# A change to a kernel

A Trainium2 kernel in raw Bass. Each change is traced through the code before it is run; then its result is given, and at the end why.

## The inputs

From the reference program:

~~~python
D_MODEL = 2048
BATCH = 1
SEQ = 128
DEPTH = 1
DEC_BATCH = 1
DEC_SEQ = 512
PAST_LEN = 128
GRID_W = 64
N_HEADS = 12
HEAD_DIM = 128
D_ATTN = N_HEADS * HEAD_DIM
D_SSM = 512
SSM_GROUP = 16
N_GROUPS = D_SSM // SSM_GROUP
STATE_DIM = 64
D_MIX = D_ATTN + D_SSM
D_IN = 3 * D_ATTN + D_SSM
WIN_H = 8
WIN_W = 16
Q_COL_BLOCK = 16
K_COL_BLOCK = 32
N_COL_BLOCKS = GRID_W // Q_COL_BLOCK
CTX_Q_BLOCK = 128
N_EXPERTS = 16
EXPERT_FF = 1024
CAPACITY_FACTOR = 2
EPS = 1e-6
NEG_INF = -1e30
kernel_name = "hymba_natten_s5_ec_diffusion_step"
~~~

The reference program's inputs, by name, type and shape:

~~~text
x_prompt: float32 [1, 128, 2048]
x_sample: float32 [1, 512, 2048]
cache_k: float32 [1, 1, 128, 12, 128]
cache_v: float32 [1, 1, 128, 12, 128]
state_ssm_re: float32 [1, 1, 2, 32, 64]
state_ssm_im: float32 [1, 1, 2, 32, 64]
c: float32 [1, 2048]
c_ctx: float32 [2048]
w_ada: float32 [1, 2048, 12288]
b_ada: float32 [1, 12288]
norm1_g: float32 [1, 2048]
norm2_g: float32 [1, 2048]
w_in: float32 [1, 2048, 5120]
q_norm_g: float32 [1, 128]
k_norm_g: float32 [1, 128]
rel_pos_bias: float32 [1, 12, 15, 31]
ssm_a_re: float32 [1, 2, 32, 64]
ssm_a_im: float32 [1, 2, 32, 64]
ssm_log_dt: float32 [1, 2, 32]
ssm_b_re: float32 [1, 2, 32, 64, 16]
ssm_b_im: float32 [1, 2, 32, 64, 16]
ssm_c_re: float32 [1, 2, 32, 16, 64]
ssm_c_im: float32 [1, 2, 32, 16, 64]
ssm_d: float32 [1, 512]
w_glu: float32 [1, 512, 512]
b_glu: float32 [1, 512]
w_out: float32 [1, 2048, 2048]
w_router: float32 [1, 2048, 16]
w_expert_gate: float32 [1, 16, 2048, 1024]
w_expert_up: float32 [1, 16, 2048, 1024]
w_expert_down: float32 [1, 16, 1024, 2048]
~~~

## The kernel

This version passes the check below. Parts that the changes do not touch are left out, as marked.

~~~python
from contextlib import ExitStack, contextmanager
import math
import numpy as np
import concourse.bass as bass
from concourse import mybir
F32 = mybir.dt.float32
U32 = mybir.dt.uint32
ALU = mybir.AluOpType
ACT = mybir.ActivationFunctionType
AX = mybir.AxisListType.X
P = 128
D = 2048
KT = D // P
N_CTX = 128
N_LAT = 512
TOK = N_CTX + N_LAT
TT = TOK // P
GRID_W = 64
ROWS = N_LAT // GRID_W
HEADS = 12
HD = 128
D_ATTN = HEADS * HD
D_SSM = 512
STATE = 64
SSM_C = 16
MIX_T = (D_ATTN + D_SSM) // P
CHUNKS_M = D_SSM // P
QS = 4
EXPERTS = 16
FF = 1024
CAP_L = 2 * N_LAT // EXPERTS
CAP_C = 2 * N_CTX // EXPERTS
SLOTS = CAP_L + CAP_C
EPS = 1e-6
NEG = -1e30
RPB_W = 31
RPB_H = 15
SPAN = 7 * RPB_W + 32 + 16
RPB_PAD = 16
SEG = 32
NSEG = N_LAT // SEG
BANK = 512
ADA_MIX = 2 * D // BANK
assert ADA_MIX // 2 == TT - 1, "a tile of x after every two pieces"
ADA_LATE = 4 * D // (8 * CHUNKS_M)
KEY_START = [0, 64, 192, 256]
VARIANT = [0, 1, 1, 2]
BIAS_OFF = [16, 8, 0]
START = 12
RING_SLOTS = 8
class Chain:
    def __init__(self, eng, sem):
        self.eng, self.sem, self.base, self.k = eng, sem, 0, 0
    def mark(self, ins):
        ins.then_inc(self.sem, 1)
        self.k += 1
    def wait(self):
        self.eng.wait_ge(self.sem, self.base + self.k)
    def link(self, ins):
        self.mark(ins)
        self.wait()
    @contextmanager
    def body(self, i, per):
        start, self.base, self.k = self.base + self.k, self.base + self.k + i * per, 0
        yield
        assert self.k == per, (self.k, per)
        self.base, self.k = start, 0
    def passed(self, n):
        self.base = self.base + n
def trunk_step(nc, t, out):
    ctx = ExitStack()
    with ctx:
        def sb(name, shape, dt=F32):
            return ctx.enter_context(nc.sbuf_tensor(name, shape, dt))
        free = []
        def sem(name):
            return ctx.enter_context(nc.semaphore(name))
        def free_sem(name, start=START):
            s = sem(name)
            free.append((s, start))
            return s
        def apart(eng):
            eng.sem_inc(s_steps, 1)
        mod_d = nc.dram_tensor("mod_rows", (2, 6 * D), F32, kind="Internal").ap()
        h2_d = nc.dram_tensor("h2_rows", (TOK, D), F32, kind="Internal").ap()
        PS = ctx.enter_context(nc.psum_tensor("PS", [P, 8 * BANK], F32))
        def bank(b, n=BANK, at=0):
            return PS[:, b * BANK + at:b * BANK + at + n]
        consts = sb("consts", [P, 352])
# ... lines 90 to 111 left out
        def at(start):
            used[0] = start
        def take(n, parts=P):
            a = used[0]
            used[0] += n
            assert used[0] <= 31880, used[0]
            return work[0:parts, a:a + n]
# ... lines 119 to 121 left out
        BT = take(2048).rearrange("p (m d c l) -> p m (d c l)", m=4, d=2, c=2)
        CT = take(3072).rearrange("p (m d c l) -> p m d c l", m=4, d=2, c=3)
# ... lines 124 to 208 left out
        RING = RING_SLOTS
        w_ring = [work[:, i * 4096:(i + 1) * 4096] for i in range(RING - 1)] + [hT_[:, 6144:6144 + 4096]]
# ... lines 211 to 213 left out
        xsT = [hT_[:, i * 1280:(i + 1) * 1280].rearrange("p (k s) -> p k s", k=KT) for i in range(2)]
        act_g = hT_[:, 2560:2560 + 8 * SLOTS]
        actT = [hT_[:, 3200 + i * 640:3840 + i * 640].rearrange("p (k s) -> p k s", k=8) for i in range(2)]
# ... lines 217 to 323 left out
        s_gate2 = sem("s_gate2")
        s_w = [sem(f"s_w{i}") for i in range(RING)]
        s_row = sem("s_row")
        s_row_to = sem("s_row_to")
        s_gath = [sem(f"s_gath{i}") for i in range(2)]
        s_xsT = sem("s_xsT")
        s_xsev = sem("s_xsev")
        s_used = free_sem("s_used")
        s_sg = sem("s_sg")
        s_hh = free_sem("s_hh")
        s_ye = free_sem("s_ye")
        s_scat = sem("s_scat")
        s_added = free_sem("s_added")
        s_cload = sem("s_cload")
        s_xss = sem("s_xss")
        s_finm = free_sem("s_finm")
        s_fin = sem("s_fin")
        s_dve = sem("s_dve")
        s_pool = sem("s_pool")
        s_biased = sem("s_biased")
        s_rsum = sem("s_rsum")
        s_rstd = sem("s_rstd")
        s_h2m = sem("s_h2m")
        y_out, new_k, new_v, st_re, st_im = (out[n] for n in ("y", "new_k", "new_v", "st_re", "st_im"))
        w_in_v = t["w_in"].rearrange("(k p) n -> p k n", p=P)
        w_ada_v = t["w_ada"].rearrange("(k p) n -> p k n", p=P)
        w_out_v = t["w_out"].rearrange("(k p) n -> p k n", p=P)
        w_gate_v = t["w_gate"].rearrange("e (k p) n -> p e k n", p=P)
        w_up_v = t["w_up"].rearrange("e (k p) n -> p e k n", p=P)
        w_down_v = t["w_down"].rearrange("e (k p) n -> p e k n", p=P)
        def done_gate_up(e):
            return 8 if isinstance(e, int) and e == 0 else 12 * e + 4
        def windows(a):
            if a == 4:
                return [(64, TT - 1, 0, P)]
            first = KEY_START[a]
            if first % P == 0:
                local = [(64, first // P, 0, P), (64 + P, first // P + 1, 0, P)]
            else:
                return [(0, first // P, 64, P), (P, first // P + 1, 0, P), (64 + 256, None, 0, P),
                        (2 * P, first // P + 2, 0, 64)]
            return local + [(64 + 256, None, 0, P)]
        def more_heads(g):
            return not isinstance(g, int) or g < HEADS - 1
        def heads_in_turn(eng, step):
            step(0, 0, 0, None)
            with eng.Fori(0, HEADS // 2 - 1) as i:
                step(2 * i + 1, 1, i, 2 * i)
                step(2 * i + 2, 0, i + 1, 2 * i + 1)
            step(HEADS - 1, 1, HEADS // 2 - 1, HEADS - 2)
            step(None, 0, None, HEADS - 1)
        block = ctx.enter_context(nc.Block())
        @block.sync
        def _(sp):
            for s, n in free:
                sp.sem_inc(s, n)
            sp.dma_start(consts[:, :], t["consts"]).then_inc(s_const, 16)
            with sp.Fori(0, ADA_MIX // 2) as i:
                for s in range(2):
                    n = 2 * i + s
                    sp.wait_ge(s_ada_mm, START + n - 1)
                    apart(sp)
                    sp.wait_ge(s_mod, START + n - 1)
                    apart(sp)
                    sp.dma_start(w_ada_ring[s], w_ada_v[:, :, bass.ds(n * BANK, BANK)]).then_inc(s_ada[s], 16)
                    sp.dma_start(b_ada_ring[s], t["b_ada"][:, bass.ds(n * BANK, BANK)].to_broadcast([2, BANK]))\
                        .then_inc(s_ada[s], 16)
            for s in range(2):
# ... lines 392 to 397 left out
            sp.wait_ge(s_tab, 1)
            with sp.Fori(0, CHUNKS_M) as m:
                sp.wait_ge(s_u, START + m)
                apart(sp)
# ... lines 402 to 410 left out
            def head_weights(h, s):
                for j in range(3):
                    sp.dma_start(w_qkv[s][:, :, j, :], w_in_v[:, :, bass.ds(h * P + j * D_ATTN, P)])\
                        .then_inc(s_wqkv[s], 16)
            def head_cache(h, s):
                sp.dma_start(kc_in[s], t["cache_k"][:, bass.ds(h * P, P)]).then_inc(s_cache[s], 16)
                sp.dma_start(vc[s], t["cache_v"][:, bass.ds(h * P, P)]).then_inc(s_cache[s], 16)
# ... lines 418 to 427 left out
            head_cache(1, 1)
            with sp.Fori(1, HEADS // 2) as i:
                for s in range(2):
                    h = 2 * i + s
# ... lines 432 to 444 left out
            for n in range(4):
                s = n % 2
                if n >= 2:
                    sp.wait_ge(s_omm, START + 5 * (n - 1))
                sp.dma_start(w_out_ring[s], w_out_v[:, :, n * BANK:(n + 1) * BANK]).then_inc(s_wout[s], 16)
                if n == 0:
                    sp.dma_start(x1, t["x"].rearrange("(t p) d -> p t d", p=P)).then_inc(s_xre, 16)
                if n >= 2:
                    sp.wait_ge(s_x1, START + 5 * (n - 1))
                for c in range(2):
                    sp.dma_start(gate1[s][:, c, :], mod_d[1 - c:2 - c, 2 * D + n * BANK:2 * D + (n + 1) * BANK]
                                 .to_broadcast([P, BANK])).then_inc(s_g1[s], 16)
            sp.wait_ge(s_pv, START + 5 * HEADS)
            sp.wait_ge(s_o, START + 5 * HEADS)
            for s in range(2):
                sp.wait_ge(s_kvout[s], 32 + 32 * (HEADS // 2))
            for dst, part in ((scale2, 4), (shift2, 3)):
                for c in range(2):
                    sp.dma_start(dst[:, c, :], mod_d[1 - c:2 - c, part * D:(part + 1) * D].to_broadcast([P, D]))\
                        .then_inc(s_n2load, 16)
            sp.dma_start(norm2, t["norm2"].to_broadcast([P, D])).then_inc(s_n2load, 16)
            sp.dma_start(w_r, t["w_router"].rearrange("(k p) e -> p k e", p=P)).then_inc(s_n2load, 16)
            def piece(e, j, r):
                dst = w_ring[r % RING]
                if j < 8:
                    src = (w_gate_v, w_up_v)[j % 2][:, bass.ds(e, 1), 4 * (j // 2):4 * (j // 2) + 4, :]
                    dst = dst.rearrange("p (k n) -> p k n", k=4)
                else:
                    src = w_down_v[:, bass.ds(e, 1), 2 * (j - 8):2 * (j - 8) + 2, :]
                    dst = dst.rearrange("p (k n) -> p k n", k=2)
                sp.dma_start(dst, src.rearrange("p e k n -> p (e k) n")).then_inc(s_w[r % RING], 16)
            sp.wait_ge(s_omm, START + 5 * 4)
            for j in range(4):
                piece(0, j, j)
            sp.wait_ge(s_x1, START + 5 * 4)
            sp.wait_ge(s_h2, TT)
            piece(0, 4, 4)
            piece(0, 5, 5)
            sp.wait_ge(s_slot, 1)
            piece(0, 6, 6)
            sp.wait_ge(s_x1out, 16 * TT)
            piece(0, 7, 7)
            def next_piece(e, j, r, before):
                sp.wait_ge(s_used, START + before + r - RING + 1)
                apart(sp)
                piece(e, j, r)
            with sp.Fori(0, EXPERTS // 2 - 1) as i:
                for s in range(2):
                    for j in range(8):
                        next_piece(2 * i + 1 + s, j, 8 + 12 * s + j, 24 * i)
                    for j in range(8, 12):
                        next_piece(2 * i + s, j, 8 + 12 * s + j, 24 * i)
            last = 24 * (EXPERTS // 2 - 1)
            for j in range(8):
                next_piece(EXPERTS - 1, j, 8 + j, last)
            for j in range(8, 12):
                next_piece(EXPERTS - 2, j, 8 + j, last)
            for j in range(8, 12):
                next_piece(EXPERTS - 1, j, 12 + j, last)
            sp.wait_ge(s_scat, 16 * EXPERTS)
        @block.scalar
        def _(act):
            act.dma_start(x_in, t["x"][0:P, :]).then_inc(s_x, 16)
            act.dma_start(crow, t["c_rows"]).then_inc(s_small, 16)
            for name, r, n in (("b_glu", 0, 4), ("ssm_d", 4, 4), ("norm1", 8, 16), ("q_norm", 24, 1), ("k_norm", 25, 1)):
                act.dma_start(prow[r:r + n, :], t[name]).then_inc(s_small, 16)
            act.dma_start(ldt, t["log_dt"]).then_inc(s_rows, 16)
            for dst, name in ((r_are, "a_re"), (r_aim, "a_im"), (r_h0r, "h0_re"), (r_h0i, "h0_im")):
                act.dma_start(dst, t[name]).then_inc(s_rows, 16)
            act.wait_ge(s_bzero, 2)
            for c, name in enumerate(("b_re", "b_im")):
                v = bexp[:, c, :].rearrange("p (t g e) -> p t g e", t=32, g=2)
                for g in range(2):
                    src = t[name].rearrange("(r g) p c -> g p r c", g=2)[g]
                    act.dma_start(v[64 * g:64 * g + 64, :, g, :], src).then_inc(s_bload, 16)
            for c, name in enumerate(("c_re", "c_im")):
                v = cexp[:, c, :].rearrange("p (t l) -> p t l", t=8)
                for q in range(QS):
                    for g in range(2):
                        src = t[name].rearrange("(m q g) c p -> q g c m p", q=QS, g=2)[q, g]
                        row = 32 * q + 16 * g
                        act.dma_start(v[row:row + 16, :, 64 * g:64 * g + 64], src).then_inc(s_cload, 16)
            act.wait_ge(s_pt, 1)
            act.wait_ge(s_pcol, 1)
            act.activation(cT[:, :], bank(0, 32, 32), ACT.Silu).then_inc(s_ct, 1)
            act.wait_ge(s_rows, 80)
            act.activation(r_tmp[0][:, 0:2], ldt, ACT.Exp).then_inc(s_ract, 1)
# ... lines 532 to 536 left out
            def x_sums(i):
                act.wait_ge(s_x, 16 * (i + 1))
                act.wait_ge(s_xt, START + 4 * i)
                act.activation(x_n, x_in, ACT.Square, accum_out=small[:, 0:1]).then_inc(s_xsum, 1)
                act.wait_ge(s_xsum, i + 1)
                act.wait_ge(s_eps, 1)
                act.activation(small[:, 1:2], small[:, 0:1], ACT.Sqrt, bias=eps[:, :], scale=1 / D).then_inc(s_xss, 1)
            def x_turned(i):
                for b in range(4):
                    act.wait_ge(s_xt, START + 4 * i + b + 1)
                    act.activation(hT[:, 4 * b:4 * b + 4, bass.ds(i * P, P)], bank(4 + b).rearrange("p (k t) -> p k t", k=4),
                                   ACT.Copy).then_inc(s_xev, 1)
            x_sums(0)
            x_turned(0)
            with act.Fori(0, ADA_MIX // 2) as i:
                act.wait_ge(s_xn, START + i + 1)
                act.dma_start(x_in, t["x"][bass.ds(i * P + P, P), :]).then_inc(s_x, 16)
                x_sums(i + 1)
                for s in range(2):
                    act.wait_ge(s_mod, START + 2 * i + s + 1)
                    act.dma_start(mod_d[:, bass.ds((2 * i + s) * BANK, BANK)], mod_ring[s]).then_inc(s_modout[s], 16)
                x_turned(i + 1)
            for n in range(4):
# ... lines 560 to 572 left out
            act.wait_ge(s_xev, START + 4 * TT)
            for k in range(KT):
                act.activation(hT[:, k, N_LAT:TOK], hT[:, k, N_LAT:TOK], ACT.Identity, bias=shift1[:, k:k + 1],
                               scale=scale1[:, k:k + 1]).then_inc(s_hctx, 1)
            def context_phases(m, j):
                act.wait_ge(s_table, 8 * m + j + 1)
                act.activation(rot[j % 3][:, :, N_LAT:TOK], rot[j % 3][:, :, 0:N_CTX], ACT.Copy).then_inc(s_rot, 1)
            act.wait_ge(s_tab, 1)
            with act.Fori(0, CHUNKS_M) as m:
                act.wait_ge(s_y, START + 8 * m)
                act.wait_ge(s_back, START + 8 * m)
# ... lines 584 to 588 left out
                for dst, src in ((E2m, E2), (E1m, E1)):
                    src = src.rearrange("p c (d m q) s -> p (c d) m (q s)", d=2, m=4)[:, :, bass.ds(m, 1), :]
                    one.append((dst.rearrange("p c d q s -> p (c d) (q s)"), src.rearrange("p a m n -> p a (m n)")))
                for n, which in enumerate((0, 5, 6)):
                    src = lanev[:, which, :].rearrange("p (d m q) -> p d m q", d=2, m=4)[:, :, bass.ds(m, 1), :]
                    one.append((lanem[:, n], src.rearrange("p d m q -> p d (m q)")))
# ... lines 595 to 627 left out
            def slot(g, gs, k):
                if g is None:
                    return
                if k < 5:
                    n, b = 5 * g + k, (gs + k) % 2
                    act.wait_ge(s_mx, START + n + 1)
                    act.wait_ge(s_pT, START + n - 1)
                    w = 3 * P if k < 4 else P
                    act.activation(probs[b][:, 64:64 + w], bank(6, w), ACT.Exp, bias=small[:, 2 + b:3 + b],
                                   accum_out=small[:, 4 + b:5 + b]).then_inc(s_ex, 1)
                if 1 <= k < 6:
# ... lines 639 to 642 left out
                    if w == 4 * P:
                        act.activation(probsT_half[64:P, 0:P], bank(7, P)[64:P, :], ACT.Copy)
                        act.activation(probsT_half[0:64, P:2 * P], bank(7, P, 3 * P)[0:64, :], ACT.Copy)
                        act.activation(probsT[:, 0:2 * P], bank(7, 2 * P, P), ACT.Copy).then_inc(s_pTev, 1)
                    else:
                        act.activation(probsT[:, 0:w], bank(7, w), ACT.Copy).then_inc(s_pTev, 1)
            def root(h, which):
                act.wait_ge(s_ss, START + 2 * h + which + 1)
                act.activation(rstd, bank(4, TOK), ACT.Sqrt, bias=eps[:, :], scale=1 / HD).then_inc(s_root, 1)
            def step(h, s, pair, g):
                gs = 1 - s
                if h is None:
                    for k in range(7):
                        slot(g, gs, k)
                    return
                slot(g, gs, 0)
                slot(g, gs, 1)
# ... lines 660 to 688 left out
            heads_in_turn(act, step)
            with act.Fori(0, 2) as i:
                for s in range(2):
                    n = 2 * i + s
                    for tt in range(TT):
                        act.wait_ge(s_x1, START + 5 * n + tt + 1)
                        act.wait_ge(s_ss2, START + 5 * n + tt)
                        act.activation(junk, x1[:, tt, bass.ds(n * BANK, BANK)], ACT.Square,
                                       accum_out=ssq[:, tt, bass.ds(n, 1)]).then_inc(s_ss2, 1)
            for tt in range(TT):
# ... lines 699 to 704 left out
                for b in range(4):
                    act.wait_ge(s_h2T, 4 * tt + b + 1)
                    if tt >= 2:
                        act.wait_ge(s_logit, tt - 1)
                    act.activation(h2T[tt % 2][:, 4 * b:4 * b + 4, :], bank(b).rearrange("p (k t) -> p k t", k=4), ACT.Copy)\
                        .then_inc(s_h2Tev, 1)
                act.wait_ge(s_nmx, tt + 1)
                act.activation(aff[:, tt, :], bank(4 + tt % 2, 16), ACT.Exp, bias=stat[:, tt, 2:3],
                               accum_out=stat[:, tt, 3:4]).then_inc(s_eaff, 1)
            act.wait_ge(s_h2out[0], 48)
            act.wait_ge(s_h2out[1], 32)
            act.wait_ge(s_logit, TT)
            act.dma_start(gate2[0:CAP_L, :], mod_d[1:2, 5 * D:6 * D].to_broadcast([CAP_L, D])).then_inc(s_gate2, 16)
            act.dma_start(gate2[CAP_L:SLOTS, :], mod_d[0:1, 5 * D:6 * D].to_broadcast([CAP_C, D])).then_inc(s_gate2, 16)
            def tokens_out(e, s):
                for b in range(4):
                    act.wait_ge(s_xsT, 4 * e + b + 1)
                    act.activation(xsT[s][:, 4 * b:4 * b + 4, :].rearrange("p k s -> p (k s)"),
                                   bank(7, 4 * SLOTS), ACT.Copy).then_inc(s_xsev, 1)
            def hidden(e):
                act.wait_ge(s_used, START + done_gate_up(e))
                act.wait_ge(s_hh, START + 2 * e)
                act.activation(act_g[:, 0:6 * SLOTS], bank(0, 6 * SLOTS), ACT.Silu).then_inc(s_sg, 1)
                act.activation(act_g[:, 6 * SLOTS:8 * SLOTS], bank(1, 2 * SLOTS), ACT.Silu).then_inc(s_sg, 1)
            act.wait_ge(s_x1out, 16 * TT)
            tokens_out(0, 0)
            hidden(0)
            tokens_out(1, 1)
            with act.Fori(0, EXPERTS // 2 - 1) as i:
                for s in range(2):
                    hidden(2 * i + 1 + s)
                    tokens_out(2 * i + 2 + s, s)
            hidden(EXPERTS - 1)
        @block.tensor
        def _(pe):
            def turn(dst, src, parts=P):
                return pe.transpose(dst, src, ident[0:parts, 0:parts])
            pe.wait_ge(s_const, 16)
            pe.wait_ge(s_small, 96)
            turn(bank(0, 26), prow, 26)
            turn(bank(0, 32, 32), crow, 32).then_inc(s_pt, 1)
            pe.wait_ge(s_rows, 80)
            pe.wait_ge(s_rdve, 3)
            for n, src in enumerate((r_tmp[2], r_tmp[7], r_tmp[6], r_tmp[10], r_tmp[11], r_h0r, r_h0i)):
                last = turn(bank(1, 32, 32 * n), src, 32)
            last.then_inc(s_lane, 1)
            def turn_x(i):
                pe.wait_ge(s_xn, START + i + 1)
                pe.wait_ge(s_xev, START + 4 * i)
                for b in range(4):
                    for k in range(4):
                        last = turn(bank(4 + b, P, k * P), x_n[:, (4 * b + k) * P:(4 * b + k + 1) * P])
                    last.then_inc(s_xt, 1)
            turn_x(0)
            pe.wait_ge(s_ct, 1)
            with pe.Fori(0, ADA_MIX // 2) as i:
                for s in range(2):
                    pe.wait_ge(s_ada[s], 32 * (i + 1))
                    pe.wait_ge(s_mod, START + 2 * i + s - 1)
                    for k in range(KT):
                        last = pe.matmul(bank(2 + s)[0:2, :], cTv[:, :, k], w_ada_ring[s][:, k, :],
                                         start=(k == 0), stop=(k == KT - 1))
                    last.then_inc(s_ada_mm, 1)
                turn_x(i + 1)
# ... lines 769 to 786 left out
            def bu(m, j):
                q, d = j // 2, j % 2
                pe.wait_ge(s_rmul, START + 8 * m + j)
                rows = slice(32 * q, 32 * q + 32)
                for c in range(2):
                    for col, n in ((0, N_LAT), (N_LAT, N_CTX)):
                        last = pe.matmul(bank(2 * c, n, col), BTm[rows, d, c, :], uT[rows, d, col:col + n],
                                         start=True, stop=True)
                last.then_inc(s_bu, 1)
            def y(m, j):
                q, d = j // 2, j % 2
                pe.wait_ge(s_back, START + 8 * m + j + 1)
                pe.wait_ge(s_backp, START + 8 * m + j + 1)
                if j == 0:
                    pe.wait_ge(s_yu, START + m)
                for col, n in ((0, N_LAT), (N_LAT, N_CTX)):
                    for x, kind in enumerate((0, 1, 2, 2)):
                        last = pe.matmul(bank(4, n, col)[32 * q:32 * q + 32, :], CTm[:, d, kind, 32 * q:32 * q + 32],
                                         back[:, x, col:col + n], start=(d == 0 and x == 0), stop=(d == 1 and x == 3))
                last.then_inc(s_y, 1)
            def late_rows(m, j):
                pe.wait_ge(s_late[j % 2], 32 * (4 * m + j // 2 + 1))
                pe.wait_ge(s_late_row, START + 8 * m + j - 1)
                dst = bank(6 + j % 2, ADA_LATE)[0:2, :]
                for k in range(KT):
                    pe.matmul(dst, cTv[:, :, k], w_late[j % 2][:, k, :], start=(k == 0), stop=False)
                pe.matmul(dst, ones[0:1, 0:2], b_late[j % 2], start=False, stop=True).then_inc(s_late_mm, 1)
            with pe.Fori(0, CHUNKS_M) as m:
                pe.wait_ge(s_wu, 16 * (m + 1))
                pe.wait_ge(s_uev, START + 2 * m)
                pe.wait_ge(s_late_row, START + 8 * m)
                pe.wait_ge(s_bcev, 8)
                for col, n, ready in ((0, N_LAT, s_hlat), (N_LAT, N_CTX, s_hctx)):
                    for k in range(KT):
                        pe.wait_ge(ready, k + 1)
                        last = pe.matmul(bank(6, n, col), w_u[:, k, :], hT[:, k, col:col + n], start=(k == 0),
                                         stop=(k == KT - 1))
                last.then_inc(s_u, 1)
                pe.wait_ge(s_smcopy, 7 * (m + 1))
# ... lines 826 to 848 left out
            def slot(g, gs, k):
                if g is None:
                    return
                if k < 5:
# ... lines 853 to 859 left out
                    if k < 4:
                        pe.matmul(bank(6, 256), q, kT[gs][:, KEY_START[k]:KEY_START[k] + 256], start=True, stop=True)
                        pe.matmul(bank(6, P, 256), q, kcT[gs], start=True, stop=True).then_inc(s_sc, 1)
                    else:
                        pe.matmul(bank(6, P), q, kT[gs][:, N_LAT:TOK], start=True, stop=True).then_inc(s_sc, 1)
                if 1 <= k < 6:
                    n = 5 * g + k - 1
# ... lines 867 to 893 left out
            def values(h, s, tile):
                if tile == 0:
                    pe.wait_ge(s_qn, h + 1)
                for k in range(KT):
                    last = pe.matmul(bank(2 * s, P, tile * P), hT[:, k, tile * P:(tile + 1) * P], w_qkv[s][:, k, 2, :],
                                     start=(k == 0), stop=(k == KT - 1))
                if tile >= 3:
                    last.then_inc(s_vmm, 1)
            def step(h, s, pair, g):
                gs = 1 - s
                if h is None:
                    for k in range(7):
                        slot(g, gs, k)
                    return
                pe.wait_ge(s_wqkv[s], 48 * (pair + 1))
                pe.wait_ge(s_kn, START + h)
                def part(which, dst, col, n, ks):
                    for k in ks:
                        last = pe.matmul(bank(dst, n, col), w_qkv[s][:, k, which, :], hT[:, k, col:col + n],
                                         start=(k == 0), stop=(k == KT - 1))
                    return last
                part(0, 2 * s, 0, N_LAT, range(0, KT // 2))
                slot(g, gs, 0)
                part(0, 2 * s, 0, N_LAT, range(KT // 2, KT))
                slot(g, gs, 1)
                part(0, 2 * s, N_LAT, N_CTX, range(KT)).then_inc(s_qmm, 1)
                pe.wait_ge(s_vev, START + 2 * h)
                part(1, 2 - 2 * s, 0, N_LAT, range(0, KT // 4))
                pe.wait_ge(s_cache[s], 32 * (pair + 1))
                pe.wait_ge(s_knev, START + h)
                pe.wait_ge(s_o, START + 5 * h - 5)
                turn(bank(5, P), kc_in[s]).then_inc(s_kcT, 1)
                part(1, 2 - 2 * s, 0, N_LAT, range(KT // 4, KT // 2))
                pe.wait_ge(s_sq, START + 2 * h + 1)
                pe.wait_ge(s_kcev, START + h + 1)
                for col, n in ((0, N_LAT), (N_LAT, N_CTX)):
                    last = pe.matmul(bank(4, n, col), ones, sq[0][:, col:col + n], start=True, stop=True)
                last.then_inc(s_ss, 1)
                slot(g, gs, 2)
                part(1, 2 - 2 * s, 0, N_LAT, range(KT // 2, KT))
                slot(g, gs, 3)
                part(1, 2 - 2 * s, N_LAT, N_CTX, range(KT)).then_inc(s_kmm, 1)
                values(h, s, 0)
                slot(g, gs, 4)
# ... lines 938 to 940 left out
                for col, n in ((0, N_LAT), (N_LAT, N_CTX)):
                    last = pe.matmul(bank(4, n, col), ones, sq[1][:, col:col + n], start=True, stop=True)
                last.then_inc(s_ss, 1)
                values(h, s, 2)
# ... lines 945 to 954 left out
            pe.wait_ge(s_o, START + 5 * HEADS)
            with pe.Fori(0, 2) as i:
                for s in range(2):
                    pe.wait_ge(s_wout[s], 16 * (i + 1))
# ... lines 959 to 966 left out
            for tt in range(TT):
                pe.wait_ge(s_h2, tt + 1)
                for b in range(4):
                    if tt:
                        pe.wait_ge(s_h2Tev, 4 * (tt - 1) + b + 1)
                    for k in range(4):
                        last = turn(bank(b, P, k * P), h2[tt % 2][:, (4 * b + k) * P:(4 * b + k + 1) * P])
                    last.then_inc(s_h2T, 1)
                if tt >= 2:
                    pe.wait_ge(s_aff, tt - 1)
                for b in range(4):
                    pe.wait_ge(s_h2Tev, 4 * tt + b + 1)
                    for k in range(4 * b, 4 * b + 4):
                        last = pe.matmul(bank(4 + tt % 2, 16), h2T[tt % 2][:, k, :], w_r[:, k, :], start=(k == 0),
                                         stop=(k == KT - 1))
                last.then_inc(s_logit, 1)
            for tt in range(TT):
                pe.wait_ge(s_aff, tt + 1)
                dst = bank(6, P, P * tt) if tt < 4 else bank(7, P)
                last = turn(dst[0:EXPERTS, :], aff[:, tt, :])
            last.then_inc(s_affT, 1)
            pe.wait_ge(s_top, 1)
            turn(bank(0, 16)[0:SLOTS, :], top_v, 16)
            turn(bank(0, 16, 16)[0:SLOTS, :], top_f, 16).then_inc(s_topT, 1)
            def turn_four(e, s, b):
                pe.wait_ge(s_xsev, 4 * e + b)
                for k in range(4 * b, 4 * b + 4):
                    last = turn(bank(7, SLOTS, (k - 4 * b) * SLOTS), xs[s][:, k * P:(k + 1) * P], SLOTS)
                last.then_inc(s_xsT, 1)
            def hidden_at(u, f):
                return bank(2 * u, SLOTS, f * SLOTS) if f < 6 else bank(1, SLOTS, (2 * u + f - 6) * SLOTS)
            def landed(r, rounds):
                pe.wait_ge(s_w[r % RING], 16 * (rounds + r // RING + 1))
            def gate_up(e, s, r0, rounds):
                pe.wait_ge(s_xsev, 4 * e + 4)
                pe.wait_ge(s_hh, START + 2 * e)
                for j in range(8):
                    landed(r0 + j, rounds)
                    u = j % 2
                    w = w_ring[(r0 + j) % RING].rearrange("p (k n) -> p k n", k=4)
                    for k in range(4 * (j // 2), 4 * (j // 2) + 4):
                        for f in range(8):
                            opens = k == 0 and (f == 0 or (f == 6 and u == 0))
                            for h in range(2):
                                last = pe.matmul(hidden_at(u, f)[64 * h:64 * h + 64, :],
                                                 w[:, k % 4, f * P + 64 * h:f * P + 64 * h + 64], xsT[s][:, k, :],
                                                 start=opens, stop=(k == KT - 1), skip_group_check=True)
                    last.then_inc(s_used, 1)
            def down(e, s, r0, rounds, tokens):
                pe.wait_ge(s_hh, START + 2 * e + 2)
                pe.wait_ge(s_ye, START + 4 * e)
                for j in range(4):
                    landed(r0 + j, rounds)
                    w = w_ring[(r0 + j) % RING].rearrange("p (k n) -> p k n", k=2)
                    for k in range(2):
                        for c in range(4):
                            last = pe.matmul(bank(3 + c)[0:SLOTS, :], actT[s][:, 2 * j + k, :],
                                             w[:, k, c * BANK:(c + 1) * BANK],
                                             start=(j == 0 and k == 0), stop=(j == 3 and k == 1))
                    last.then_inc(s_used, 1)
                    if tokens is not None:
                        if j == 0:
                            pe.wait_ge(s_gath[tokens[1]], tokens[2])
                        turn_four(tokens[0], tokens[1], j)
            for e in range(2):
                pe.wait_ge(s_gath[e], 16)
                for b in range(4):
                    turn_four(e, e, b)
                if e == 0:
                    gate_up(0, 0, 0, 0)
            with pe.Fori(0, EXPERTS // 2 - 1) as i:
                for s in range(2):
                    gate_up(2 * i + 1 + s, 1 - s, 8 + 12 * s, 3 * i)
                    down(2 * i + s, s, 16 + 12 * s, 3 * i, (2 * i + 2 + s, s, 16 * (i + 2)))
            last_round = 3 * (EXPERTS // 2 - 1)
            gate_up(EXPERTS - 1, 1, 8, last_round)
            down(EXPERTS - 2, 0, 16, last_round, None)
            down(EXPERTS - 1, 1, 20, last_round, None)
        @block.vector
        def _(dve):
            ch = Chain(dve, s_dve)
            TT_, TS_, STT = dve.tensor_tensor, dve.tensor_scalar, dve.scalar_tensor_tensor
            dve.wait_ge(s_pt, 1)
            dve.tensor_copy(pcol[:, :], bank(0, 26)).then_inc(s_pcol, 1)
            dve.wait_ge(s_pcol, 1)
            ch.link(TS_(q_gain[:, :], q_gain_raw, HD ** -0.5, None, ALU.mult))
            dve.memset(eps[:, :], EPS).then_inc(s_eps, 1)
            dve.wait_ge(s_rows, 80)
            dve.wait_ge(s_ract, 1)
            r = r_tmp
            for half in range(2):
                cols = slice(64 * half, 64 * half + 64)
                dt = r[0][:, half:half + 1]
                ch.mark(TS_(r[3][:, cols], r_aim[:, cols], dt, None, ALU.mult))
                last = TS_(r[1][:, cols], r_are[:, cols], dt, None, ALU.mult)
                if half == 0:
                    ch.mark(last)
            last.then_inc(s_rdve, 1)
            ch.wait()
            MAGIC = 1.5 * 2.0 ** 23
            C1 = 6.28125
            C2 = float(np.float32(np.floor((2 * math.pi - C1) * 2 ** 21) / 2 ** 21))
            C3 = 2 * math.pi - C1 - C2
            ch.link(TS_(r[5], r[3], 1 / (2 * math.pi), MAGIC, ALU.mult, ALU.add))
            ch.link(TS_(r[5], r[5], MAGIC, None, ALU.subtract))
            ch.link(STT(r[4], r[5], -C1, r[3], ALU.mult, ALU.add))
            ch.link(STT(r[4], r[5], -C2, r[4], ALU.mult, ALU.add))
            ch.link(STT(r[4], r[5], -C3, r[4], ALU.mult, ALU.add))
# ... lines 1075 to 1082 left out
            ch.link(TT_(r[13], r_aim, r_aim, ALU.mult))
            ch.mark(TS_(r[8], r[8], 1.0, None, ALU.subtract))
            ch.link(TT_(r[12], r[12], r[13], ALU.add))
            ch.mark(dve.reciprocal(r[12], r[12]))
# ... lines 1087 to 1096 left out
            def x_norm(i):
                dve.wait_ge(s_xss, i + 1)
                ch.link(dve.reciprocal(small[:, 9:10], small[:, 1:2]))
                TS_(x_n, x_in, small[:, 9:10], None, ALU.mult).then_inc(s_xn, 1)
            x_norm(0)
            with dve.Fori(0, ADA_MIX // 2) as i, ch.body(i, 1):
                x_norm(i + 1)
                for s in range(2):
# ... lines 1105 to 1117 left out
            dve.wait_ge(s_xev, START + 4 * TT)
            for k in range(KT):
                TS_(hT[:, k, 0:N_LAT], hT[:, k, 0:N_LAT], scale1[:, 16 + k:17 + k], shift1[:, 16 + k:17 + k], ALU.mult,
                    ALU.add).then_inc(s_hlat, 1)
            def rotate_in(m, j):
                dve.wait_ge(s_rot, 8 * m + j + 1)
                dve.wait_ge(s_bu, 8 * m + j + 1)
                R = rot[j % 3]
                for x, (src, ph) in enumerate(((0, 0), (2, 1), (2, 0), (0, 1))):
                    last = TT_(prod[j % 2][:, x], bank(src, TOK), R[:, ph], ALU.mult)
                last.then_inc(s_rmul, 1)
# ... lines 1129 to 1142 left out
            def rotate_back(m, j):
# ... lines 1144 to 1147 left out
                dve.wait_ge(s_y, START + n)
                for x, (c, ph) in enumerate(((0, 0), (1, 1))):
                    for sl in ((slice(0, TOK),) if d == 0 else (slice(0, N_LAT), slice(N_LAT, TOK))):
                        dst = back[:, x, sl] if d == 0 else back[:, x, sl][:, ::-1]
                        last = TT_(dst, gsc[:, c, sl], rot[j % 3][:, ph, sl], ALU.mult)
# ... lines 1153 to 1191 left out
            def slot(g, gs, k):
                if g is None:
                    return
                if k < 5:
# ... lines 1196 to 1198 left out
                    if k < 4:
                        dve.wait_ge(s_biasm, START + g + 1)
                        TT_(bank(6, 256), bank(6, 256), biasm[gs][:, VARIANT[k], :], ALU.add).then_inc(s_biased, 1)
                        dve.wait_ge(s_biased, 4 * g + k + 1)
                    dve.tensor_reduce(small[:, 2 + b:3 + b], bank(6, w), AX, ALU.max, negate=True).then_inc(s_mx, 1)
                if k >= 2:
                    a, n = k - 2, 5 * g + k - 2
# ... lines 1206 to 1214 left out
            def normed(h, s, which, dst, src, gain, done):
                dve.wait_ge(s_root, START + 2 * h + which + 1)
                dve.reciprocal(rstd, rstd).then_inc(s_rstd, 1)
                dve.wait_ge(s_rstd, 2 * h + which + 1)
                STT(dst, bank(src, TOK), gain, rstd, ALU.mult, ALU.mult).then_inc(done, 1)
# ... lines 1220 to 1250 left out
            def norm(tt):
                c = 0 if tt < 4 else 1
                dve.wait_ge(s_nroot, tt + 1)
                ch.link(dve.reciprocal(stat[:, tt, 1:2], stat[:, tt, 5:6]))
                if tt >= 2:
                    dve.wait_ge(s_h2out[tt % 2], 16 * (tt // 2))
                    dve.wait_ge(s_h2T, 4 * (tt - 1))
                STT(h2[tt % 2], x1[:, tt, :], stat[:, tt, 1:2], scale2[:, c, :], ALU.mult, ALU.mult).then_inc(s_h2m, 1)
            def route(tt):
                dve.wait_ge(s_logit, tt + 1)
                dve.tensor_reduce(stat[:, tt, 2:3], bank(4 + tt % 2, 16), AX, ALU.max, negate=True).then_inc(s_nmx, 1)
                dve.wait_ge(s_eaff, tt + 1)
                ch.link(dve.reciprocal(stat[:, tt, 4:5], stat[:, tt, 3:4]))
                TS_(aff[:, tt, :], aff[:, tt, :], stat[:, tt, 4:5], None, ALU.mult).then_inc(s_aff, 1)
            for tt in range(TT + 1):
                if tt < TT:
# ... lines 1267 to 1287 left out
            ch.mark(dve.tensor_copy(slot_gate, bank(0, 16)[0:SLOTS, :]))
            dve.tensor_copy(slot_row, bank(0, 16, 16)[0:SLOTS, :]).then_inc(s_slot, 1)
            ch.wait()
            dve.wait_ge(s_gate2, 32)
            def hidden(e, s):
                dve.wait_ge(s_used, START + done_gate_up(e))
                dst = actT[s].rearrange("p k s -> p (k s)")
                dve.wait_ge(s_sg, 2 * e + 1)
                TT_(dst[:, 0:6 * SLOTS], bank(2, 6 * SLOTS), act_g[:, 0:6 * SLOTS], ALU.mult).then_inc(s_hh, 1)
                dve.wait_ge(s_sg, 2 * e + 2)
                TT_(dst[:, 6 * SLOTS:8 * SLOTS], bank(1, 2 * SLOTS, 2 * SLOTS), act_g[:, 6 * SLOTS:8 * SLOTS], ALU.mult)\
                    .then_inc(s_hh, 1)
            def result(e, s):
                dve.wait_ge(s_added, START + e)
                dve.wait_ge(s_used, START + 12 * e + (20 if not isinstance(e, int) or e < EXPERTS - 1 else 12))
                for j in range(4):
                    cols = slice(j * BANK, (j + 1) * BANK)
                    STT(y_e[s][:, cols], bank(3 + j)[0:SLOTS, :], slot_gate[:, bass.ds(e, 1)], gate2[:, cols],
                        ALU.mult, ALU.mult).then_inc(s_ye, 1)
            hidden(0, 0)
            with dve.Fori(0, EXPERTS // 2 - 1) as i:
# ... lines 1309 to 1315 left out
        def _(pool):
            ch = Chain(pool, s_pool)
            TT_ = pool.tensor_tensor
            pool.memset(mixT_[:, 4096:4096 + 2048], 0.0).then_inc(s_bzero, 1)
            pool.memset(cexp.rearrange("p c n -> p (c n)"), 0.0).then_inc(s_bzero, 1)
            def complex_product(re, im, a, b, scratch):
                t0, t1 = scratch
                ch.mark(TT_(t0, a[0], b[0], ALU.mult))
                ch.link(TT_(t1, a[1], b[1], ALU.mult))
                ch.link(TT_(re, t0, t1, ALU.subtract))
                ch.mark(TT_(t0, a[0], b[1], ALU.mult))
                ch.link(TT_(t1, a[1], b[0], ALU.mult))
                ch.link(TT_(im, t0, t1, ALU.add))
            pool.wait_ge(s_bload, 64)
            pool.wait_ge(s_pcol, 2)
            def spread(x):
                return x.rearrange("p (t n) -> p t n", t=32)
# ... lines 1333 to 1357 left out
            def table(m, j):
# ... lines 1359 to 1364 left out
                R = rot[j % 3]
                e1 = [E1m[:, c, d, q, :].unsqueeze(2).to_broadcast([P, NSEG, SEG]) for c in range(2)]
                e2 = [E2m[:, c, d, q, :].unsqueeze(1).to_broadcast([P, NSEG, SEG]) for c in range(2)]
                def grid(x):
                    return x[:, 0:N_LAT].rearrange("p (a s) -> p a s", a=NSEG)
# ... lines 1370 to 1379 left out
            def add_parts(m, j):
                n = 8 * m + j
                pool.wait_ge(s_rmul, START + n + 1)
                apart(pool)
                pool.wait_ge(s_scan, START + n)
                apart(pool)
                pr = prod[j % 2]
                ch.mark(TT_(rin[:, 0], pr[:, 0], pr[:, 1], ALU.add))
                TT_(rin[:, 1], pr[:, 2], pr[:, 3], ALU.subtract).then_inc(s_radd, 1)
# ... lines 1389 to 1436 left out
            for tt in range(TT):
                pool.wait_ge(s_h2m, tt + 1)
                apart(pool)
                TT_(h2[tt % 2], h2[tt % 2], shift2[:, 0 if tt < 4 else 1, :], ALU.add).then_inc(s_h2, 1)
            def rows_of(e):
                return slot_row[:, e:e + 1] if isinstance(e, int) else slot_row[:, bass.ds(e, 1)]
            def gather(e, s):
                if not isinstance(e, int) or e > 1:
                    pool.wait_ge(s_xsT, 4 * e - 4)
                    apart(pool)
                pool.tensor_copy(row_from[s], rows_of(e)).then_inc(s_row, 1)
                pool.wait_ge(s_row, e + 1)
                apart(pool)
                pool.indirect_dma_start(xs[s], None, h2_d, bass.IndirectOffsetOnAxis(ap=row_from[s], axis=0))\
                    .then_inc(s_gath[s], 16)
            def scatter(e, s):
                if not isinstance(e, int) or e > 0:
                    pool.wait_ge(s_scat, 16 * e)
                    apart(pool)
                pool.sem_inc(s_added, 1)
                pool.tensor_copy(row_to[s], rows_of(e)).then_inc(s_row_to, 1)
                pool.wait_ge(s_row_to, e + 1)
                apart(pool)
                pool.wait_ge(s_ye, START + 4 * e + 4)
                apart(pool)
                pool.indirect_dma_start(y_out, bass.IndirectOffsetOnAxis(ap=row_to[s], axis=0), y_e[s], None,
                                        compute_op=ALU.add).then_inc(s_scat, 16)
# ... lines 1464 to 1475 left out
            scatter(EXPERTS - 1, 1)
            pool.wait_ge(s_scat, 16 * EXPERTS)
def kernel(**inputs):
    import numpy as _np
# ... lines 1480 to 1508 left out
    t = {n: nc.dram_tensor(f"in_{n}", v.shape, _mybir.dt.from_np(v.dtype), kind="ExternalInput").ap()
         for n, v in arrays.items()}
    shapes = {"y": (TOK, D), "new_k": (P, D_ATTN), "new_v": (P, D_ATTN), "st_re": (32, P), "st_im": (32, P)}
    out = {n: nc.dram_tensor(f"out_{n}", s, F32, kind="ExternalOutput").ap() for n, s in shapes.items()}
# ... lines 1513 to 1520 left out
~~~

## The check

Each version is built for the chip and then run in the instruction-level simulator with its race detector on. The run must end, and the outputs must be finite and agree with the reference within bounds. A version can fail by a data race, a semaphore race, a deadlock, NaN or inf, wrong values, a read of memory that it has not written, or a refusal by the build. The simulator fills memory that was never written with NaN and refuses most reads of bytes that still belong to an earlier tile.

## Change 1, to the kernel above

~~~diff
--- before.py
+++ after.py
@@ -351,8 +351,12 @@
         w_gate_v = t["w_gate"].rearrange("e (k p) n -> p e k n", p=P)
         w_up_v = t["w_up"].rearrange("e (k p) n -> p e k n", p=P)
         w_down_v = t["w_down"].rearrange("e (k p) n -> p e k n", p=P)
+        ORDER = [0, 8, 1, 2, 9, 3, 4, 10, 5, 6, 11, 7]
+        USED = [0, 2, 1, 3, 5, 4, 6, 8, 7, 9, 11, 10]
+        def used_up_to(r):
+            return r + 1 if r < 8 else r - (r - 8) % 12 + USED[(r - 8) % 12] + 1
         def done_gate_up(e):
-            return 8 if isinstance(e, int) and e == 0 else 12 * e + 4
+            return 8 if isinstance(e, int) and e == 0 else 12 * e + 7
         def windows(a):
             if a == 4:
                 return [(64, TT - 1, 0, P)]
@@ -485,20 +489,16 @@
             sp.wait_ge(s_x1out, 16 * TT)
             piece(0, 7, 7)
             def next_piece(e, j, r, before):
-                sp.wait_ge(s_used, START + before + r - RING + 1)
+                sp.wait_ge(s_used, START + before + used_up_to(r - RING))
                 apart(sp)
                 piece(e, j, r)
+            for q, j in enumerate(ORDER):
+                next_piece(1 if j < 8 else 0, j, 8 + q, 0)
             with sp.Fori(0, EXPERTS // 2 - 1) as i:
                 for s in range(2):
-                    for j in range(8):
-                        next_piece(2 * i + 1 + s, j, 8 + 12 * s + j, 24 * i)
-                    for j in range(8, 12):
-                        next_piece(2 * i + s, j, 8 + 12 * s + j, 24 * i)
+                    for q, j in enumerate(ORDER):
+                        next_piece(2 * i + 2 + s - j // 8, j, 20 + 12 * s + q, 24 * i)
             last = 24 * (EXPERTS // 2 - 1)
-            for j in range(8):
-                next_piece(EXPERTS - 1, j, 8 + j, last)
-            for j in range(8, 12):
-                next_piece(EXPERTS - 2, j, 8 + j, last)
             for j in range(8, 12):
                 next_piece(EXPERTS - 1, j, 12 + j, last)
             sp.wait_ge(s_scat, 16 * EXPERTS)
@@ -732,8 +732,8 @@
             tokens_out(1, 1)
             with act.Fori(0, EXPERTS // 2 - 1) as i:
                 for s in range(2):
+                    tokens_out(2 * i + 2 + s, s)
                     hidden(2 * i + 1 + s)
-                    tokens_out(2 * i + 2 + s, s)
             hidden(EXPERTS - 1)
         @block.tensor
         def _(pe):
@@ -997,51 +997,58 @@
                 return bank(2 * u, SLOTS, f * SLOTS) if f < 6 else bank(1, SLOTS, (2 * u + f - 6) * SLOTS)
             def landed(r, rounds):
                 pe.wait_ge(s_w[r % RING], 16 * (rounds + r // RING + 1))
-            def gate_up(e, s, r0, rounds):
+            def gate_up(s, j, r, rounds):
+                landed(r, rounds)
+                u = j % 2
+                w = w_ring[r % RING].rearrange("p (k n) -> p k n", k=4)
+                for k in range(4 * (j // 2), 4 * (j // 2) + 4):
+                    for f in range(8):
+                        opens = k == 0 and (f == 0 or (f == 6 and u == 0))
+                        for h in range(2):
+                            last = pe.matmul(hidden_at(u, f)[64 * h:64 * h + 64, :],
+                                             w[:, k % 4, f * P + 64 * h:f * P + 64 * h + 64], xsT[s][:, k, :],
+                                             start=opens, stop=(k == KT - 1), skip_group_check=True)
+                last.then_inc(s_used, 1)
+            def down(e, s, k, r, rounds):
+                if k % 2 == 0:
+                    landed(r, rounds)
+                w = w_ring[r % RING].rearrange("p (k n) -> p k n", k=2)
+                for c in range(4):
+                    if k == 0:
+                        pe.wait_ge(s_ye, START + 4 * (e - 1) + c + 1)
+                    last = pe.matmul(bank(3 + c)[0:SLOTS, :], actT[s][:, k, :], w[:, k % 2, c * BANK:(c + 1) * BANK],
+                                     start=(k == 0), stop=(k == 7))
+                if k % 2 == 1:
+                    last.then_inc(s_used, 1)
+            def expert(e, s, r0, rounds, tokens):
                 pe.wait_ge(s_xsev, 4 * e + 4)
                 pe.wait_ge(s_hh, START + 2 * e)
                 for j in range(8):
-                    landed(r0 + j, rounds)
-                    u = j % 2
-                    w = w_ring[(r0 + j) % RING].rearrange("p (k n) -> p k n", k=4)
-                    for k in range(4 * (j // 2), 4 * (j // 2) + 4):
-                        for f in range(8):
-                            opens = k == 0 and (f == 0 or (f == 6 and u == 0))
-                            for h in range(2):
-                                last = pe.matmul(hidden_at(u, f)[64 * h:64 * h + 64, :],
-                                                 w[:, k % 4, f * P + 64 * h:f * P + 64 * h + 64], xsT[s][:, k, :],
-                                                 start=opens, stop=(k == KT - 1), skip_group_check=True)
-                    last.then_inc(s_used, 1)
-            def down(e, s, r0, rounds, tokens):
-                pe.wait_ge(s_hh, START + 2 * e + 2)
-                pe.wait_ge(s_ye, START + 4 * e)
-                for j in range(4):
-                    landed(r0 + j, rounds)
-                    w = w_ring[(r0 + j) % RING].rearrange("p (k n) -> p k n", k=2)
-                    for k in range(2):
-                        for c in range(4):
-                            last = pe.matmul(bank(3 + c)[0:SLOTS, :], actT[s][:, 2 * j + k, :],
-                                             w[:, k, c * BANK:(c + 1) * BANK],
-                                             start=(j == 0 and k == 0), stop=(j == 3 and k == 1))
-                    last.then_inc(s_used, 1)
-                    if tokens is not None:
-                        if j == 0:
-                            pe.wait_ge(s_gath[tokens[1]], tokens[2])
-                        turn_four(tokens[0], tokens[1], j)
+                    gate_up(s, j, r0 + ORDER.index(j), rounds)
+                    down(e - 1, 1 - s, j, r0 + ORDER.index(8 + j // 2), rounds)
+                    if tokens is not None and j % 2 == 1:
+                        if j == 1:
+                            pe.wait_ge(s_gath[1 - s], tokens)
+                        turn_four(e + 1, 1 - s, j // 2)
             for e in range(2):
                 pe.wait_ge(s_gath[e], 16)
                 for b in range(4):
                     turn_four(e, e, b)
                 if e == 0:
-                    gate_up(0, 0, 0, 0)
-            with pe.Fori(0, EXPERTS // 2 - 1) as i:
-                for s in range(2):
-                    gate_up(2 * i + 1 + s, 1 - s, 8 + 12 * s, 3 * i)
-                    down(2 * i + s, s, 16 + 12 * s, 3 * i, (2 * i + 2 + s, s, 16 * (i + 2)))
-            last_round = 3 * (EXPERTS // 2 - 1)
-            gate_up(EXPERTS - 1, 1, 8, last_round)
-            down(EXPERTS - 2, 0, 16, last_round, None)
-            down(EXPERTS - 1, 1, 20, last_round, None)
+                    for j in range(8):
+                        if j == 0:
+                            pe.wait_ge(s_xsev, 4)
+                        gate_up(0, j, j, 0)
+            expert(1, 1, 8, 0, 32)
+            with pe.Fori(0, EXPERTS // 2 - 2) as i:
+                expert(2 * i + 2, 0, 20, 3 * i, 16 * (i + 2))
+                expert(2 * i + 3, 1, 32, 3 * i, 16 * (i + 3))
+            rounds = 3 * (EXPERTS // 2 - 2)
+            expert(EXPERTS - 2, 0, 20, rounds, 16 * (EXPERTS // 2))
+            expert(EXPERTS - 1, 1, 32, rounds, None)
+            pe.wait_ge(s_hh, START + 2 * EXPERTS)
+            for k in range(8):
+                down(EXPERTS - 1, 1, k, 44 + k // 2, rounds)
         @block.vector
         def _(dve):
             ch = Chain(dve, s_dve)
~~~

### Trace

1. The hunks, in order.
 - Names: adds `ORDER`, `USED` and `used_up_to`; `done_gate_up(e)` goes from 12e+4 to 12e+7.
 - SP: weight pieces come in a new order over the eight `w_ring` slots, with new `s_used` thresholds; the first twelve leave the loop.
 - ACT: `tokens_out` (bank 7, `xsT`) now precedes `hidden` (banks 0, 1, `act_g`).
 - PE: gate/up (banks 0-2) of expert e alternates with down (banks 3-6) of e-1 and the transposes (bank 7) of e+1. The `s_hh`, `s_ye`, `s_gath` and `s_xsev` waits move.

2. Does `USED` match the order in which PE finishes pieces? `expert` runs gate_up(j), then down k=j, and down increments `s_used` only at odd k. The finish order is 0, 1, 8, 2, 3, 9, 4, 5, 10, 6, 7, 11. `ORDER` is 0, 8, 1, 2, 9, 3, 4, 10, 5, 6, 11, 7. The finish indices in load order are 0, 2, 1, 3, 5, 4, 6, 8, 7, 9, 11, 10. That is exactly `USED`.

3. Can a load overwrite a piece still being read?
 - First twelve loads: r=8..15 wait for 1..8 uses. r=16 needs piece 8, giving 8-0+0+1=9. r=17 needs piece 9 (j=8), giving 9-1+2+1=11. r=18 gives 10 and r=19 gives 12. All match step 2.
 - Loop, i=0, s=0, q=0: r=20 needs piece 12 (q=4), giving 12-4+5+1=14, the sixth finish of expert 1. `before` = 24i keeps the residue mod 12, so middle trips hold: i=3 gives 72+14=86 for piece 84.
 - Tail: r=20 with `last`=168 is piece 188 and needs piece 180; 168+14=182, and directly 180-4+5+1=182.
 A down piece's increment sits on its k-odd matmul. The Trainium skill's TensorE page says matmuls complete in program order, so the k-even reads are covered.

4. Do the contents agree with the reader?
 - The SP loop loads gate/up of 2i+2+s and, through `j // 8`, down of 2i+1+s. Its last trip ends at expert 15 and down of 14; the tail loads down of 15. The total is 8+12+168+4=192 pieces.
 - PE uses r0=8, then 20 and 32 with rounds 3i, and each pair is 24 pieces, three ring turns. The final pair has rounds=18: 20+144=164=8+12·13, right for expert 14. The last down has 44+144=188, slot 4, and SP's r=20 is also slot 4. `landed` asks for 16·(18+5+1)=384, that slot's 24th load. No second load of a slot starts before its use, so no other increment can meet the wait.

5. Can the ring lock up? Uses trail load order by at most one position: g1 (q=2) needs q=1 loaded too, while the threshold for loading r asks for at most r-6 uses. When PE needs piece r it has already finished at least r-1 others. No cycle closes.

6. Is `hidden(e)` started only after all gate/up? Expert e begins after 12e-4 uses, and g7 is the eleventh: 12e+7. D11 may still run, but it writes banks 3-6 and reads `actT[1-s]`, while hidden reads banks 0-2 and writes `actT[s]`. The earlier reader of `actT[s]`, down(e-2), finished inside expert(e-1). `result(e)` waits for 12e+20, which is the end of expert(e+1) at 12(e+1)+8; for e=15 it waits for 192, the total.

7. Which waits left with the removed down? The old `s_hh` wait START+2e+2 becomes expert's START+2e, which for down(e-1) is the same number. It protects banks 0-2 and the new `actT`. The final down has its own START+32. Expert 0 drops START+0, which only the initial credit met; its bank 0 follows the `slot_row` copy through the gather and `s_gath`.

8. Is the finer `s_ye` wait enough for banks 3-6? Down(e) before bank 3+c waits START+4(e-1)+c+1, and result(e-1) increments after reading bank 3+c. For e=0 this is 9..12, met by the credit of 12. For e=2, c=0 it is 17, the first STT of result(1). While PE writes bank 3, DVE may read bank 4; the Trainium skill's PSUM page makes collisions a matter of one bank and quadrant, so these are apart.

9. Are the accumulation groups disturbed by interleaving? Gate/up opens banks 0 and 1 at j=0 and bank 2 at j=1, with up's columns of bank 1 after the clear. Down opens only 3-6, and transposes only bank 7. A `first_mm` clears one bank, so no partial sum is touched.

10. Tokens: are the gather counts right? Expert 1 waits `s_gath[0]`≥32, for gathers 0 and 2. Expert 2 waits `s_gath[1]`≥32; expert 3 waits `s_gath[0]`≥48; expert 14 waits `s_gath[1]`≥128, the eighth. `turn_four(e + 1, 1 - s, ...)` leads ACT to write `xsT[1-s]` while gate/up reads `xsT[s]`. The old readers, expert e-1, precede those transposes on PE. A gather into xs waits `s_xsT`≥4e-4.

11. Could ACT and PE wait on each other? PE's b=1 turn needs the first copy of tokens_out(e+1), and that now stands before hidden(e) on ACT. Its fourth copy needs the turn after D11, which waits for nothing in hidden(e). Then hidden(e) runs, and expert(e+1) waits for both. In the prologue hidden(0) needs 8 uses, all before PE's turns for expert 1; `s_xsev`≥4 precedes `gate_up(0, ...)`.

12. Pool's and part of DVE's loop are left out. The old code already needed gather(e+2) before down(e) finished. The new wait also stands before down(e) finishes. Scatter(e-1) and result(e-1) need only 12e+8 uses, reached before expert(e+1). Either order of hidden(e) and result(e-1) on DVE works.

13. Weighing: no fault was found. The riskiest new access is the out-of-order reuse of `w_ring`, closed by `sp.wait_ge(s_used, START + before + used_up_to(r - RING))`; next is the early write of banks 3-6, closed by the per-bank `s_ye` wait. The forecast is that the version passes, with small doubt from the unprinted Pool and DVE loops.

Verdict before the run: it passes the check (chance of passing: 91 in 100).

### Result

The version passed the check. It also gave the right result on a Trainium2 chip.

## Why change 1 passed

A near version deadlocked:

~~~text
DeadlockException: Deadlock detected!
simulate(): machine quiescent with 40 timeline(s) still parked — deadlock:
  core 0 I-467: parked on SemWait { wait: SyncWait { sync_type: semaphore, id: 232, ant_name: Some("s_used"), wait_mode: sem_ge_reg, wait_value: None, wait_reg: Some("SP_tmp_464") }, receive_overhead_ns: 0 }
  core 0 I-4711: parked on SemWait { wait: SyncWait { sync_type: semaphore, id: 231, ant_name: Some("s_xsev"), wait_mode: sem_ge_imm, wait_value: Some(9), wait_reg: None }, receive_overhead_ns: 29 }
[cut]
~~~

From that version to this one:

~~~diff
--- before.py
+++ after.py
@@ -733,6 +733,6 @@
             with act.Fori(0, EXPERTS // 2 - 1) as i:
                 for s in range(2):
+                    tokens_out(2 * i + 2 + s, s)
                     hidden(2 * i + 1 + s)
-                    tokens_out(2 * i + 2 + s, s)
             hidden(EXPERTS - 1)
         @block.tensor
~~~

The easiest place to break is the order of two calls on ACT. In `expert(1, 1, 8, 0, 32)` PE turns tokens of expert 2 between the weight pieces of expert 1, and `turn_four` for b=1 runs `pe.wait_ge(s_xsev, 4 * e + b)`, which is 9. `tokens_out(0, 0)` and `tokens_out(1, 1)` give only 8, so the first copy of `tokens_out(2, 0)` must come next.

In the near version `hidden(1)` stood before it. `hidden(1)` waits for `s_used` at START + 19 = 31. PE stands in the b=1 turn with 8 + 6 = 14 uses done, a value of 26, and cannot reach the later pieces. The message shows I-4711 parked on `s_xsev` with value 9, which is very likely this wait. I-467 on `s_used` is likely SP, starved behind PE; its value is in a register.

The rule comes from the code: ACT runs its stream in order, so a copy that PE needs partway through gate/up may not stand behind a wait for all of it. The swap meets it: the four turns of expert 2 wait for `s_xsev` 8 to 11, where 8 comes from `tokens_out(1, 1)` and 9 to 11 from `tokens_out(2, 0)`, and `hidden(1)` follows.

Before the change the old order was safe because `gate_up(...)` finished all eight pieces before `down(...)` reached any turn.

The trace in hindsight. The forecast was right. Step 11 decided it: it asked whether ACT and PE could wait on each other and named the first copy standing before `hidden(e)`, the very pair the near version reversed. It gave no counts for that pair; they are 9 against 8 on `s_xsev`, and 31 against 26 on `s_used`. Step 12 rests on left-out Pool and DVE loop lines; the pass settles, for the simulator, that they supply the gathers and results in time, and the separate chip run gave the right result.

To carry over. When work that needs another engine's copies is moved between the pieces of a phase, check on that engine whether those copies are queued behind a wait for the whole phase. Count both semaphores at the first interleaved wait that needs a copy so queued.
